# A change to a kernel

A Trainium2 kernel in Tile. Each change is traced through the code before it is run; then its result is given, and at the end why.

## The inputs

From the reference program:

~~~python
D_MODEL = 2048
BATCH = 1
SEQ = 256
DEPTH = 1
HEAD_DIM = 128
NSA_HEADS = 8
NSA_KV_HEADS = 2
CMP_LEN = 32
CMP_STRIDE = 16
CMP_HIDDEN = 2 * HEAD_DIM
SEL_BLOCK = 64
SEL_TOP_N = 16
NSA_WINDOW = 512
NSA_Q_CHUNK = 64
SWA_HEADS = 8
SWA_KV_HEADS = 2
SWA_WINDOW = 128
MOBA_HEADS = 8
MOBA_KV_HEADS = 2
MOBA_BLOCK = 256
MOBA_TOP_K = 3
MOBA_Q_CHUNK = 16
BAND_BLOCK = 128
N_BUCKETS = 32
BUCKET_MAX_DIST = 128
TOTAL_HEADS = NSA_HEADS + SWA_HEADS + MOBA_HEADS
N_BRANCHES = 3
MIX_WIDTH = NSA_HEADS * HEAD_DIM
D_FF = 4 * D_MODEL
RMS_EPS = 1e-6
NEG_INF = -1e30
FORCE_SCORE = 1e30
TINY = 1e-30
SPLIT_POINTS = tuple(int(v) for v in np.cumsum(SPLIT_SIZES)[:-1])
D_IN = sum(SPLIT_SIZES)
MEM_LEN = 256
EPS = 1e-6
POOL_WINDOWS = (2, 4, 8, 16)
POOL_GROUP_DIM = D_MODEL // 8
POOL_DIM = POOL_GROUP_DIM * len(POOL_WINDOWS)
HGRN_DK = 128
HGRN_DV = 128
HGRN_HEADS = D_MODEL // 256
HGRN_DIM = HGRN_HEADS * HGRN_DK
MIX_DIM = POOL_DIM + HGRN_DIM
IN_DIM = POOL_DIM + 4 * HGRN_DIM
def setup_inputs(seed=0):
    out = dict(first_inputs(seed))
    for name, value in second_inputs(seed + 1).items():
        if name != "x":
            out[name + "_2"] = value
    return out
def setup_inputs(seed=0):
    import zlib
    import numpy as np
    out = dict(_drawn_inputs(seed))
    spreads = {}
    factors = {'cmp_pos': 2.849,
     'swa_sinks': 8.0,
     'norm_mix': 7.232,
     'pool_scale_2': 3.863,
     'hgrn_norm_2': 8.0,
     'norm_xattn_2': 6.613,
     'norm_mem_2': 4.675,
     'norm_final_2': 7.973,
     'norm_mlp': 3.277,
     'norm_ffn_2': 8.0}
    for name, (base, spread) in spreads.items():
        noise = np.random.default_rng([zlib.crc32(name.encode()), seed]).standard_normal(out[name].shape)
        drawn = base * np.exp(spread * noise) if base else spread * noise
        out[name] = jnp.asarray(drawn.astype(out[name].dtype))
    for name, factor in factors.items():
        out[name] = (out[name] * factor).astype(out[name].dtype)
    return out
~~~

## The kernel

This version passes the check below. Parts that the changes do not touch are left out, as marked.

~~~python
import math
from contextlib import ExitStack
import numpy as np
import concourse.bass as bass
import concourse.tile as tile
from concourse import mybir
F32 = mybir.dt.float32
F32R = mybir.dt.float32r
I32 = mybir.dt.int32
U8 = mybir.dt.uint8
AF = mybir.ActivationFunctionType
ALU = mybir.AluOpType
AX = mybir.AxisListType
PSUM = bass.MemoryType.PSUM
DRAM = bass.MemoryType.DRAM
D = 2048
S = 256
P = 128
HD = 128
KK = 2
CB = 512
EPS = 1e-6
TINY = 1e-30
NEG = -1e30
N_LEVELS = 8
def _blocks(w, cols=None):
    w = np.asarray(w)
    k, n = w.shape
    w = w.reshape(k // (P * KK), KK, P, n // CB, CB)
    return np.ascontiguousarray(w.transpose(3, 0, 2, 1, 4))
def _col(v):
    v = np.asarray(v).reshape(-1)
    return np.ascontiguousarray(v.reshape(-1, P).T)
def _nat(x):
    return np.ascontiguousarray(np.asarray(x).reshape(2, P, -1).transpose(1, 0, 2))
def _trans(x):
    x = np.asarray(x).reshape(S, -1).T
    return np.ascontiguousarray(x.reshape(-1, P, S).transpose(1, 0, 2))
def _bucket(dist):
    n = np.maximum(dist, 0)
    ratio = np.log(np.maximum(n, 1).astype(np.float32) / np.float32(16)) / np.float32(math.log(8.0))
    large = np.minimum(16 + (ratio * np.float32(16)).astype(np.int32), 31)
    return np.where(n < 16, n, large)
# ... lines 44 to 78 left out
    band = np.zeros((4, S, S), f)
# ... lines 80 to 82 left out
        band[g] = ((d >= 0) & (d < w)).astype(f) / cnt[None, :] - (d == 0).astype(f)
# ... lines 84 to 88 left out
def _prepare(i):
# ... lines 90 to 105 left out
    w1 = g["cmp_w1"][0].reshape(2, 8, 4, P, 256)
# ... lines 107 to 126 left out
    a["router"] = np.ascontiguousarray(r.reshape(16, P, 20).transpose(1, 0, 2))
    a["w_gate"] = np.stack([_blocks(g["w_gate_2"][0, e])[0] for e in range(16)])
    a["w_up"] = np.stack([_blocks(g["w_up_2"][0, e])[0] for e in range(16)])
    a["w_down"] = np.stack([_blocks(g["w_down_2"][0, e]) for e in range(16)])
    a.update(_constants())
    return a
class Operand:
    def __init__(self, alloc, kt, name, n=S):
        self.per = 1024 // n
        self.hi = [alloc([self.per, n], F32R, name + "h") for _ in range(kt // self.per)]
        self.lo = [alloc([self.per, n], F32R, name + "l") for _ in range(kt // self.per)]
    def at(self, k, ts):
        g, j = divmod(k, self.per)
        return self.hi[g][:, j, ts], self.lo[g][:, j, ts]
    def group(self, k0, n, ts):
        g, j = divmod(k0, self.per)
        return self.hi[g][:, j:j + n, ts], self.lo[g][:, j:j + n, ts]
def tile_model(ctx, tc, A, out, dbg=None, upto=99):
    nc = tc.nc
    sb = ctx.enter_context(tc.tile_pool(name="sb", bufs=1))
    ps = ctx.enter_context(tc.tile_pool(name="ps", bufs=1, space=PSUM))
    dr = ctx.enter_context(tc.tile_pool(name="dr", bufs=1, space=DRAM))
    V, SC, G, T = nc.vector, nc.scalar, nc.gpsimd, nc.tensor
    N_RAW, N_HI, N_LO, N_S4, N_S2 = 6, 3, 3, 33, 9
    def s4(shape, dt=F32, name="s4"):
        return sb.tile([P] + shape, dt, tag="S4", bufs=N_S4, name=name)
    def s2(shape, dt=F32, name="s2"):
        assert int(np.prod(shape)) <= 512
        return sb.tile([P] + shape, dt, tag="S2", bufs=N_S2, name=name)
    def tiny(shape, dt=F32, name="tn", bufs=16):
        assert int(np.prod(shape)) <= 8
        return sb.tile([P] + shape, dt, tag="tiny", bufs=bufs, name=name)
    def keep(shape, name, dt=F32, p=P):
        return sb.tile([p] + shape, dt, tag="k_" + name, name=name)
    def const(name, eng=None, dt=F32):
        a = A[name]
        t = sb.tile(list(a.shape), dt, tag="k_" + name, name=name)
        (eng or nc.gpsimd).dma_start(t, a)
        return t
    def acc(name="acc"):
        return ps.tile([P, CB], F32, tag="acc", bufs=4, name=name)
    def misc(name="ms", dt=F32):
        return ps.tile([P, CB], dt, tag="ms", bufs=4, name=name)
    def bc(ap, n):
        return ap.unsqueeze(len(ap.shape)).to_broadcast(list(ap.shape) + [n])
    def row_all(name, off, n):
        a = A[name]
        return bass.AP(tensor=a.tensor, offset=a.offset + off, ap=[[0, P], [1, n]])
    def dump(name, ap):
        if dbg is not None and name in dbg:
            nc.sync.dma_start(dbg[name], ap)
    def wtile(src, shape, eng=None):
        raw = sb.tile([P] + shape, F32, tag="raw", bufs=N_RAW, name="raw")
        (eng or nc.sync).dma_start(raw, src)
        hi = sb.tile([P] + shape, F32R, tag="whi", bufs=N_HI, name="whi")
        SC.copy(hi, raw)
        lo = sb.tile([P] + shape, F32R, tag="wlo", bufs=N_LO, name="wlo")
        V.tensor_sub(lo, raw, hi.bitcast(F32))
        return hi, lo
    def mm3(o, x, wh, wl, first, last):
        xh, xl = x
        T.matmul(o, xh, wh, start=first, stop=False)
        T.matmul(o, xh, wl, start=False, stop=False)
        T.matmul(o, xl, wh, start=False, stop=last)
    TS = [slice(0, P), slice(P, 2 * P)]
    def dense_block(x, kt, src):
        p = [acc(), acc()]
        for kq in range(kt // KK):
            wh, wl = wtile(src[kq], [KK, CB])
            for k in range(KK):
                kk = kq * KK + k
                for t in range(2):
                    mm3(p[t], x.at(kk, TS[t]), wh[:, k], wl[:, k], kk == 0, kk == kt - 1)
        return p
    def split(dst, src, scale=None):
        h, l = dst
        if scale is None:
            SC.copy(h, src)
            V.tensor_sub(l, src, h.bitcast(F32))
        else:
            SC.mul(h, src, scale)
            V.scalar_tensor_tensor(l, src, scale, h.bitcast(F32), op0=ALU.mult, op1=ALU.subtract)
    def transposed(nat, n=4, mk=None):
        p = (mk or misc)("tp")
        for j in range(n):
            T.transpose(p[:, j * P:(j + 1) * P], nat[:, j * P:(j + 1) * P], ident)
        return p[:, :n * P].rearrange("p (j t) -> p j t", j=n)
    def operand(kt, name):
        return Operand(s4, kt, name)
    def norm_operand(dst, k0, t, nat, gain):
        p = transposed(nat)
        y = s2([4, P], name="gx")
        V.tensor_mul(y, p, bc(gain[:, k0:k0 + 4], P))
        split(dst.group(k0, 4, TS[t]), y)
    def sumsq(ss, t, j, src):
        sq = s2([CB], name="sq")
        SC.activation(sq, src, AF.Square, accum_out=ss[:, t, j:j + 1])
    def rstd_of(ss, n, name, m=2):
        v = keep([m], "rsv" + name)
        V.tensor_reduce(v, ss, op=ALU.add, axis=AX.X)
        return rstd_from(v, n, name, m)
    def rstd_from(v, n, name, m=2):
        r = keep([m], "rsr" + name)
        q = keep([m], "rsq" + name)
        V.tensor_scalar(v, v, 1.0 / n, EPS, op0=ALU.mult, op1=ALU.add)
        G.tensor_tensor(r, v, mhalf[:, 0:1].to_broadcast([P, m]), op=ALU.pow)
        V.tensor_mul(q, r, r)
        V.tensor_mul(q, q, v)
        V.tensor_scalar(q, q, -0.5, 1.5, op0=ALU.mult, op1=ALU.add)
        V.tensor_mul(r, r, q)
        return r
    def times(r, c, name):
        y = keep([r.shape[1]], name)
        V.tensor_scalar(y, r, c, None, op0=ALU.mult)
        return y
    gain1 = const("norm_mix", nc.sync)
    ident = const("c_ident")
# ... lines 244 to 246 left out
    for c in range(4):
        cs = slice(4 * c, 4 * c + 4)
        xt = s4([4, S], name="xt")
        nc.sync.dma_start(xt, A["x_tr"][:, cs])
        V.tensor_mul(xt, xt, bc(gain1[:, cs], S))
        split(h1.group(4 * c, 4, slice(0, S)), xt)
    def gated(tiles, after):
        for tl in tiles:
            flat = tl.rearrange("p a b -> p (a b)") if len(tl.shape) == 3 else tl
            V.tensor_copy(flat[:, 0:1], after)
    def load_nat(name, eng, after=None):
        ts = []
        for nb in range(4):
            x = s4([2, CB], name="xn")
            if after is not None:
                gated([x], after)
            eng.dma_start(x, A[name][:, :, nb * CB:(nb + 1) * CB])
            ts.append(x)
        return ts
    def stats(tiles, name):
        ss = keep([2, 4], "ss" + name)
        for nb in range(4):
            for t in range(2):
                sumsq(ss, t, nb, tiles[nb][:, t])
        return rstd_of(ss, D, name)
    r1 = stats(load_nat("x_nat", nc.gpsimd), "n1")
    rq = times(r1, HD ** -0.5, "rq")
    rh = times(r1, 0.5, "rh")
    relb = const("rel_bias")
    oneh, mrow, brow = [s2([CB], name="b%d" % j) for j in range(3)]
    nc.gpsimd.dma_start(oneh[:32], A["c_onehot"])
    nc.gpsimd.dma_start(mrow[:24], A["c_maskrow"])
    pb = misc("pb")
    T.matmul(pb[:24, :], relb, oneh[:32], start=True, stop=True)
    V.tensor_add(brow[:24], pb[:24, :], mrow[:24])
    bdr = dr.tile([24, CB], F32, name="bdr")
    nc.gpsimd.dma_start(bdr, brow[:24])
    def bias_tile(h0, nh=4, j0=0, n=S):
        b = s4([nh, n], name="bias")
        src = bass.AP(tensor=bdr.tensor, offset=bdr.offset + h0 * CB + 384 - j0 - n, ap=[[1, P], [CB, nh], [1, n]])
        nc.gpsimd.dma_start(b, src)
        return b
    def backward(b, h0, nh, c, n, step=1):
        base = b[:, h0, c:c + 1]
        return bass.AP(tensor=base.tensor, offset=base.offset,
                       ap=[list(base.ap[0]), [b.shape[2], nh], [-step, n]])
    def evac_nat(p, scale, mk=None):
        y = s2([CB], name="nat")
        SC.mul(y, p, scale)
        return y
    def block_T(p, dst, j0, scale):
        for t in range(2):
            tp = transposed(evac_nat(p[t], scale[:, t:t + 1]))
            V.tensor_copy(dst[:, j0:j0 + 4, TS[t]], tp)
    def evac_block(p, scale, name):
        y = s4([2, CB], name=name)
        for t in range(2):
            SC.mul(y[:, t], p[t], scale[:, t:t + 1])
        return y
    W = A["w_in"]
    akT = s4([4, S], name="akT")
    block_T(dense_block(h1, 16, W[0]), akT, 0, r1)
    def q_blocks(w, name):
        qs = []
        for j in range(2):
            q = s4([4, S], name=name)
            block_T(dense_block(h1, 16, w[j]), q, 0, rq)
            qs.append(q)
        return qs
    aqT = q_blocks(W[1:3], "aqT")
# ... lines 317 to 330 left out
    V.tensor_scalar(agate, agate, 0.5, 0.5, op0=ALU.mult, op1=ALU.add)
# ... lines 332 to 352 left out
        pc = acc("pc")
# ... lines 354 to 373 left out
        po = misc("po")
# ... lines 375 to 388 left out
    def probs(qT, h0, kT, bias, t, gate=None, sink=None):
        nh = 4 if t == 0 else 2
        nk = P * (t + 1)
        Ps = []
        for b in range(4 // nh):
            hl = b * nh
            hh = h0 + hl
            sp = misc("sp")
            sv = sp.rearrange("p (h k) -> p h k", h=nh)
            for j in range(nh):
                T.matmul(sv[:, j], qT[:, hl + j, TS[t]], kT[:, :nk], start=True, stop=True)
            L = s2([nh, nk], name="L")
            V.tensor_add(L, sv, backward(bias, hl, nh, nk - 1, nk))
            nm = tiny([nh], name="nm")
            V.tensor_reduce(nm, L, op=ALU.max, axis=AX.X, negate=True)
            if sink is not None:
                V.tensor_tensor(nm, nm, sink[0][:, hh:hh + nh], op=ALU.min)
            sm = tiny([nh], name="sm")
            for j in range(nh):
                SC.activation(L[:, j], L[:, j], AF.Exp, bias=nm[:, j:j + 1], accum_out=sm[:, j:j + 1])
            if sink is not None:
                e = tiny([nh], name="es")
                V.tensor_add(e, sink[1][:, hh:hh + nh], nm)
                SC.activation(e, e, AF.Exp)
                V.tensor_add(sm, sm, e)
            V.tensor_scalar(sm, sm, TINY, None, op0=ALU.max)
            V.reciprocal(sm, sm)
            if gate is not None:
                V.tensor_mul(sm, sm, gate[:, hh:hh + nh])
            V.tensor_mul(L, L, bc(sm, nk))
            Ps.append(L)
        pt = s4([t + 1, CB], name="PT")
        for kb in range(t + 1):
            tp = misc("tp")
            for j in range(4):
                T.transpose(tp[:, j * P:(j + 1) * P], Ps[j // nh][:, j % nh, kb * P:(kb + 1) * P], ident)
            SC.copy(pt[:, kb], tp)
        return pt
    def pv(o, pt, v, t, first, last):
        for kb in range(t + 1):
            T.matmul(o, v[:, kb], pt[:, kb], start=first and kb == 0, stop=last and kb == t)
    def as4(p):
        return p.rearrange("p (j t) -> p j t", j=4)
    biases = [bias_tile(0), bias_tile(4)]
# ... lines 433 to 435 left out
    for t in range(2):
# ... lines 437 to 440 left out
        L = s2([8, 16], name="Lc")
# ... lines 442 to 444 left out
        for kv in range(2):
# ... lines 446 to 450 left out
        V.tensor_reduce(nm, Lv, op=ALU.max, axis=AX.X)
# ... lines 452 to 455 left out
        V.tensor_reduce(sm, Lv, op=ALU.add, axis=AX.X)
        V.tensor_scalar(sm, sm, TINY, None, op0=ALU.max)
# ... lines 458 to 460 left out
        tp = misc("tpc")
        T.transpose(tp[:, :P], L.rearrange("p a b -> p (a b)"), ident)
        V.tensor_copy(ptc[:, t], tp[:, :P])
    for kv in range(2):
        h0 = 4 * kv
        for t in range(2):
            psel = probs(aqT[kv], h0, akT[:, kv], biases[kv], t, gate=agate[:, t, 1:24:3])
            pwin = probs(aqT[kv], h0, akT[:, 2 + kv], biases[kv], t, gate=agate[:, t, 2:24:3])
            o = misc("o")
            pv(o, psel, av[:, :, kv * P:(kv + 1) * P], t, True, False)
            pv(o, pwin, av[:, :, 256 + kv * P:256 + (kv + 1) * P], t, False, False)
            for j in range(4):
                T.matmul(o[:, j * P:(j + 1) * P], Vz[:, h0 + j], ptc[:, t], start=False, stop=j == 3)
            split(bra.group(h0, 4, TS[t]), as4(o))
    if dbg and "bra" in dbg:
        dump_op(nc, dbg["bra"], bra)
    if upto <= 1:
        return
    snk = keep([8], "snk")
    nc.gpsimd.dma_start(snk, row_all("sinks", 0, 8))
    nsnk = keep([8], "nsnk")
    V.tensor_scalar(nsnk, snk, -1.0, None, op0=ALU.mult)
    def plain_branch(w, h_off, name, sink=None):
        p = dense_block(h1, 16, w[0])
        kT = s4([2, S], name=name + "kT")
        v = s4([2, S], name=name + "v")
        for t in range(2):
            y = s2([S], name="nat")
            SC.mul(y, p[t][:, :S], r1[:, t:t + 1])
            SC.mul(v[:, t], p[t][:, S:], r1[:, t:t + 1])
            V.tensor_copy(kT[:, :, TS[t]], transposed(y, 2))
        qT = q_blocks(w[1:3], name + "q")
        op = operand(8, name)
        for kv in range(2):
            bias = bias_tile(h_off + 4 * kv)
            for t in range(2):
                pp = probs(qT[kv], 4 * kv, kT[:, kv], bias, t, sink=sink)
                o = misc("o")
                pv(o, pp, v[:, :, kv * P:(kv + 1) * P], t, True, True)
                split(op.group(4 * kv, 4, TS[t]), as4(o))
        return op
    brb = plain_branch(W[5:8], 8, "brb", sink=(nsnk, snk))
    brc = plain_branch(W[8:11], 16, "brc")
    for n, op in (("brb", brb), ("brc", brc)):
        if dbg and n in dbg:
            dump_op(nc, dbg[n], op)
    if upto <= 2:
        return
    mixed = [s4([2, CB], name="mixed") for _ in range(4)]
    mixT = None
    for m, op in enumerate((bra, brb, brc)):
        if m == 2:
            mixT = operand(16, "mixT")
        for nb in range(4):
            pg = dense_block(h1, 16, W[11 + 4 * m + nb])
            gate = []
            for t in range(2):
                g = s2([CB], name="mg")
                SC.activation(g, pg[t], AF.Tanh, scale=rh[:, t:t + 1])
                gate.append(g)
            py = dense_block(op, 8, A["w_branch"][m, nb])
            for t in range(2):
                if m == 0:
                    V.scalar_tensor_tensor(mixed[nb][:, t], gate[t], 1.0, py[t], op0=ALU.add, op1=ALU.mult)
                else:
                    V.scalar_tensor_tensor(gate[t], gate[t], 1.0, py[t], op0=ALU.add, op1=ALU.mult)
                    V.tensor_add(mixed[nb][:, t], mixed[nb][:, t], gate[t])
# ... lines 528 to 536 left out
    def residual_block(nb, p, ss, h, gain):
        for t in range(2):
            V.tensor_add(x[nb][:, t], x[nb][:, t], p[t])
            finish_block(nb, t, ss, h, gain)
    def finish_block(nb, t, ss, h, gain):
        sumsq(ss, t, nb, x[nb][:, t])
        norm_operand(h, 4 * nb, t, x[nb][:, t], gain)
    def dump_x(name):
        if dbg and name in dbg:
            for nb in range(4):
                nc.sync.dma_start(dbg[name][:, :, nb * CB:(nb + 1) * CB], x[nb])
    ss2 = keep([2, 4], "ss2")
    for nb in range(4):
# ... lines 550 to 554 left out
    def mlp_in(c):
        hid = operand(16, "hid")
        for nb in range(4):
            p = dense_block(h2, 16, A["w_mlp_in"][4 * c + nb])
            for t in range(2):
                y = s2([CB], name="hn")
                SC.activation(y, p[t], AF.Relu, scale=r2[:, t:t + 1])
                V.tensor_mul(y, y, y)
                split(hid.group(4 * nb, 4, TS[t]), transposed(y))
        return hid
    gain3 = const("norm_mix_2")
    h3 = None
    ssa, ssb = keep([2, 4], "ssa"), keep([2, 4], "ssb")
    hids = [mlp_in(0)]
    for c in range(4):
        if c < 3:
            hids.append(mlp_in(c + 1))
        if c == 3:
            h3 = operand(16, "h3")
        for nb in range(4):
            if c == 3:
                gf = s2([CB], name="gf")
                nc.gpsimd.dma_start(gf, row_all("norm_final_row", nb * CB, CB))
            p = dense_block(hids[c], 16, A["w_mlp_out"][c, nb])
            for t in range(2):
                xt = x[nb][:, t]
                V.tensor_add(xt, xt, p[t])
                if c == 3:
                    sumsq(ssa, t, nb, xt)
                    V.tensor_mul(xt, xt, gf)
                    sumsq(ssb, t, nb, xt)
                    norm_operand(h3, 4 * nb, t, xt, gain3)
    ra = rstd_of(ssa, D, "na")
    vb = keep([2], "vb")
    V.tensor_reduce(vb, ssb, op=ALU.add, axis=AX.X)
    V.tensor_mul(vb, vb, ra)
    V.tensor_mul(vb, vb, ra)
    rab = rstd_from(vb, D, "nb")
    V.tensor_mul(rab, rab, ra)
    dump_x("x2")
    if upto <= 5:
        return
    W = A["w_in_2"]
    rab_h = times(rab, 0.5, "rab_h")
    one = keep([1], "one")
    V.memset(one, 1.0)
    lev = s4([8, P], F32R, name="lev")
    lev8 = s2([4, P], F32R, name="lev8")
    for dst, k0 in ((lev, 0), (lev8, 8)):
        n = dst.shape[1]
        raw = s4([n, P], name="levraw")
        gated([raw], rab[:, 0:1])
        nc.gpsimd.dma_start(raw, A["c_levels"][:, k0:k0 + n])
        SC.copy(dst, raw)
    lmask = keep([N_LEVELS, P], "lmask", U8)
    lmf = s4([N_LEVELS, P], name="lmf")
    gated([lmf], rab[:, 0:1])
    nc.gpsimd.dma_start(lmf, A["c_levelmask"])
    V.tensor_copy(lmask, lmf)
    hgn = keep([P], "hgn")
    nc.gpsimd.dma_start(hgn, row_all("hgrn_norm_2", 0, P))
    mixT2 = operand(16, "mixT2")
    def hgrn_half(hb):
        l0, d, lm = [s2([CB], name="lb%d" % j) for j in range(3)]
        nc.gpsimd.dma_start(l0, row_all("hgrn_lb", hb * CB, CB))
        nc.gpsimd.dma_start(d, row_all("hgrn_lb", 1024 + hb * CB, CB))
        V.tensor_sub(d, d, l0)
        V.scalar_tensor_tensor(l0, d, -1.0, d, op0=ALU.mult, op1=ALU.max)
        SC.activation(l0, l0, AF.Exp, scale=-1.0)
        SC.activation(l0, l0, AF.Ln, bias=one)
        V.scalar_tensor_tensor(l0, d, 0.0, l0, op0=ALU.max, op1=ALU.add)
        V.tensor_sub(lm, d, l0)
        def b2(ap):
            return ap.unsqueeze(1).to_broadcast([P, 2, CB])
        f = evac_block(dense_block(h3, 16, W[2 + hb]), rab, "f")
        a = s4([2, CB], name="a")
        b = s4([2, CB], name="b")
        V.scalar_tensor_tensor(a, f, -1.0, f, op0=ALU.mult, op1=ALU.max)
        SC.activation(a, a, AF.Exp, scale=-1.0)
        SC.activation(a, a, AF.Ln, bias=one)
        V.scalar_tensor_tensor(a, f, 0.0, a, op0=ALU.min, op1=ALU.subtract)
        V.tensor_sub(f, a, f)
        V.tensor_add(f, f, b2(lm))
        SC.activation(f, f, AF.Exp)
        V.tensor_add(a, a, b2(d))
        V.scalar_tensor_tensor(b, a, -1.0, a, op0=ALU.mult, op1=ALU.max)
        SC.activation(b, b, AF.Exp, scale=-1.0)
        SC.activation(b, b, AF.Ln, bias=one)
        V.scalar_tensor_tensor(a, a, 0.0, b, op0=ALU.max, op1=ALU.add)
        V.tensor_sub(a, a, b2(l0))
        lf = (s4([2, CB], F32R, name="lfh"), s4([2, CB], F32R, name="lfl"))
        split(lf, a)
        def silu2(p, name):
            y = s4([2, CB], name=name)
            for t in range(2):
                th = s2([CB], name="th")
                SC.activation(th, p[t], AF.Tanh, scale=rab_h[:, t:t + 1])
                SC.mul(y[:, t], p[t], rab[:, t:t + 1])
                V.scalar_tensor_tensor(y[:, t], th, 1.0, y[:, t], op0=ALU.add, op1=ALU.mult)
            return y
        q = silu2(dense_block(h3, 16, W[hb]), "q")
        qT = s4([4, S], name="qT")
# ... lines 657 to 665 left out
        for h in range(4):
# ... lines 667 to 670 left out
            for t in range(2):
                E = s4([8, P], name="E")
# ... lines 673 to 686 left out
                for half in range(2):
                    sp = misc("hs")
                    for j in range(4):
                        l = 4 * half + j
                        lhs, rhs = (kt, qt) if l == 0 else (E[:, l], E[:, l])
                        T.matmul(sp[:, j * P:(j + 1) * P], lhs, rhs, start=True, stop=True)
                    for j in range(4):
                        V.copy_predicated(sc[:, t], lmask[:, 4 * half + j], sp[:, j * P:(j + 1) * P])
            sp = misc("ho")
            T.matmul(sp[:, :P], E0[0][:, 0], E0[1][:, 0], start=True, stop=True)
            V.tensor_copy(sc[:, 2], sp[:, :P])
            po = misc("o")
            T.matmul(po[:, 0:P], sc[:, 0], v[:, 0, hd], start=True, stop=True)
            T.matmul(po[:, P:2 * P], sc[:, 1], v[:, 1, hd], start=True, stop=False)
            T.matmul(po[:, P:2 * P], sc[:, 2], v[:, 0, hd], start=False, stop=True)
            for t in range(2):
                V.tensor_copy(o2[t][:, h], po[:, t * P:(t + 1) * P])
        for t in range(2):
            sq = s2([4, P], name="sq")
# ... lines 706 to 708 left out
            r = rstd_from(vs, P, "h%d%d" % (hb, t), 4)
            V.tensor_mul(o2[t], o2[t], as4(g[:, t]))
            V.tensor_mul(o2[t], o2[t], bc(r, P))
            split(mixT2.group(8 + 4 * hb, 4, TS[t]), transposed(o2[t].rearrange("p a b -> p (a b)")), 0.5)
    for hb in range(2):
        hgrn_half(hb)
    u = [evac_block(dense_block(h3, 16, W[8 + j]), rab, "u") for j in range(2)]
    pws = keep([8], "pws")
    nc.gpsimd.dma_start(pws, A["pool_scale_2"])
    for g in range(4):
        band = s2([2, S], name="band")
        nc.gpsimd.dma_start(band, A["c_band"][:, :, g])
        pw = s2([2, S], name="pw")
        nc.gpsimd.dma_start(pw, A["pool_w"][:, g])
        pp = misc("pp")
        for c in range(2):
            cc = 2 * (g % 2) + c
            for s in range(2):
                T.matmul(pp[:, c * S:(c + 1) * S], u[g // 2][:, s, cc * P:(cc + 1) * P], band[:, s],
                         start=s == 0, stop=s == 1)
        pT = s2([2, S], name="pT")
        V.tensor_copy(pT.rearrange("p a b -> p (a b)"), pp)
        po = misc("po")
        for dd in range(2):
            for c in range(2):
                T.matmul(po[:, dd * S:(dd + 1) * S], pw[:, c, dd * P:(dd + 1) * P], pT[:, c], start=c == 0, stop=c == 1)
        for dd in range(2):
            k = 2 * g + dd
            h, l = mixT2.at(k, slice(0, S))
            split((h, l), po[:, dd * S:(dd + 1) * S], pws[:, k:k + 1])
    if dbg and "mixT2" in dbg:
        dump_op(nc, dbg["mixT2"], mixT2)
    if upto <= 6:
        return
# ... lines 743 to 745 left out
    for nb in range(4):
        p = dense_block(mixT2, 16, A["w_out_2"][nb])
        for t in range(2):
            V.scalar_tensor_tensor(x[nb][:, t], x[nb][:, t], ra[:, t:t + 1], p[t], op0=ALU.mult, op1=ALU.add)
            finish_block(nb, t, ss5, h5, gain5)
    r5 = rstd_of(ss5, D, "n5")
# ... lines 752 to 768 left out
    oT = operand(16, "oT")
    for j in range(4):
        kT = s4([4, S], name="xkT")
        block_T(dense_block(memh, 16, A["xwk"][j]), kT, 0, rm)
        v = evac_block(dense_block(memh, 16, A["xwv"][j]), rm, "xv")
        qT = s4([4, S], name="xqT")
        block_T(dense_block(h5, 16, A["xwq"][j]), qT, 0, r5q)
        sp = misc("xs")
        for t in range(2):
            for k in range(4):
                T.matmul(sp[:, t * S:(t + 1) * S], qT[:, k, TS[t]], kT[:, k], start=k == 0, stop=k == 3)
        sv = sp.rearrange("p (t m) -> p t m", t=2)
        nm, sm = tiny([2], name="nm"), tiny([2], name="sm")
        V.tensor_reduce(nm, sv, op=ALU.max, axis=AX.X, negate=True)
        L = s2([2, S], name="xL")
        for t in range(2):
            SC.activation(L[:, t], sv[:, t], AF.Exp, bias=nm[:, t:t + 1], accum_out=sm[:, t:t + 1])
        V.reciprocal(sm, sm)
        V.tensor_mul(L, L, bc(sm, S))
        tp = misc("tp")
        for mb in range(2):
            for t in range(2):
                T.transpose(tp[:, mb * S + t * P:mb * S + (t + 1) * P], L[:, t, mb * P:(mb + 1) * P], ident)
        pT = s2([2, S], name="xPT")
        V.tensor_copy(pT.rearrange("p a b -> p (a b)"), tp)
        for b in range(2):
            po = misc("xo")
            for dd in range(2):
                d0 = (2 * b + dd) * P
                for mb in range(2):
                    T.matmul(po[:, dd * S:(dd + 1) * S], v[:, mb, d0:d0 + P], pT[:, mb], start=mb == 0, stop=mb == 1)
            split(oT.group(4 * j + 2 * b, 2, slice(0, S)), po.rearrange("p (a b) -> p a b", a=2))
    gain6 = const("norm_ffn_col")
    wr = s2([16, 20], name="wr")
    gated([wr], r5[:, 0:1])
    nc.gpsimd.dma_start(wr, A["router"])
    ss6 = keep([2, 4], "ss6")
    prt = [misc("prt%d" % t) for t in range(2)]
    for nb in range(4):
        p = dense_block(oT, 16, A["xwo"][nb])
        for t in range(2):
            xt = x[nb][:, t]
            V.tensor_add(xt, xt, p[t])
            sumsq(ss6, t, nb, xt)
            y = s2([4, P], name="gx")
            V.tensor_mul(y, transposed(xt), bc(gain6[:, 4 * nb:4 * nb + 4], P))
            for j in range(4):
                k = 4 * nb + j
                T.matmul(prt[t][:, :20], y[:, j], wr[:, k], start=k == 0, stop=k == 15)
    r6 = rstd_of(ss6, D, "n6")
    dump_x("x4")
    if upto <= 8:
        return
    hn = []
    for nb in range(4):
        gr = s2([CB], name="gr")
        nc.gpsimd.dma_start(gr, row_all("norm_ffn_2_row", nb * CB, CB))
        y = s4([2, CB], name="hn")
        hi = s4([2, CB], F32R, name="hnh")
        for t in range(2):
            V.scalar_tensor_tensor(y[:, t], x[nb][:, t], r6[:, t:t + 1], gr, op0=ALU.mult, op1=ALU.mult)
        lo = s4([2, CB], F32R, name="hnl")
        if dbg and "h" in dbg:
            nc.sync.dma_start(dbg["h"][:, :, nb * CB:(nb + 1) * CB], y)
        split((hi, lo), y)
        hn.append((hi, lo))
    def small(shape, name):
        return keep(shape, "rt_" + name)
    down4 = const("c_down4")
    before = const("c_before")
    iota = const("c_iota")
    ones = keep([P], "ones")
    V.memset(ones, 1.0)
    dn = down4.unsqueeze(1).to_broadcast([P, 2, 4])
    def first_max(z, name):
        m = small([2], name + "m")
        V.tensor_reduce(m, z, op=ALU.max, axis=AX.X)
        o = small([2, 4], name + "o")
        V.tensor_tensor(o, z, bc(m, 4), op=ALU.is_equal)
        V.tensor_mul(o, o, dn)
        f = small([2], name + "f")
        V.tensor_reduce(f, o, op=ALU.max, axis=AX.X)
        V.tensor_tensor(o, o, bc(f, 4), op=ALU.is_equal)
        return m, o
    lg = small([2, 20], "lg")
    for t in range(2):
        V.tensor_scalar(lg[:, t], prt[t][:, :20], r6[:, t:t + 1], None, op0=ALU.mult)
    gm4, gs4 = small([2], "gm"), small([2], "gs")
    pg = small([2, 4], "pg")
    V.tensor_reduce(gm4, lg[:, :, 0:4], op=ALU.max, axis=AX.X)
    V.tensor_sub(pg, lg[:, :, 0:4], bc(gm4, 4))
    SC.activation(pg, pg, AF.Exp)
    V.tensor_reduce(gs4, pg, op=ALU.add, axis=AX.X)
    V.reciprocal(gs4, gs4)
    V.tensor_mul(pg, pg, bc(gs4, 4))
    ptop, oh = first_max(pg, "g")
    le = small([2, 4, 4], "le")
    V.tensor_mul(le, lg[:, :, 4:20].rearrange("p t (g e) -> p t g e", g=4), bc(oh, 4))
    sel = small([2, 4], "sel")
    V.tensor_reduce(sel, le.rearrange("p t g e -> p t e g"), op=ALU.add, axis=AX.X)
    v1, oh1 = first_max(sel, "a")
    V.scalar_tensor_tensor(sel, oh1, NEG, sel, op0=ALU.mult, op1=ALU.add)
    v2, oh2 = first_max(sel, "b")
    e2, w1 = small([2], "e2"), small([2], "w1")
    V.tensor_sub(e2, v2, v1)
    SC.activation(e2, e2, AF.Exp)
    V.tensor_scalar(w1, e2, 1.0, None, op0=ALU.add)
    V.reciprocal(w1, w1)
    V.tensor_mul(w1, w1, ptop)
    V.tensor_scalar(w1, w1, 0.5, None, op0=ALU.mult)
    V.tensor_mul(e2, e2, w1)
    comb = small([2, 4], "comb")
    V.tensor_mul(oh1, oh1, bc(w1, 4))
    V.tensor_mul(oh2, oh2, bc(e2, 4))
    V.tensor_add(comb, oh1, oh2)
    pr = misc("pr")
    T.matmul(pr[:, 0:4], before, oh[:, 0], start=True, stop=True)
    T.matmul(pr[:, 4:8], before, oh[:, 1], start=True, stop=False)
    T.matmul(pr[:, 4:8], ones, oh[:, 0], start=False, stop=True)
    T.matmul(pr[:, 8:12], ones, oh[:, 0], start=True, stop=False)
    T.matmul(pr[:, 8:12], ones, oh[:, 1], start=False, stop=True)
    rk4, rank = small([2, 4], "rk4"), small([2], "rank")
    V.tensor_mul(rk4, pr[:, 0:8].rearrange("p (t g) -> p t g", t=2), oh)
    V.tensor_reduce(rank, rk4, op=ALU.add, axis=AX.X)
    def group_round(slot0, member, weights):
        Pm = s2([2, P], F32R, name="Pm")
        for t in range(2):
            V.tensor_scalar(Pm[:, t], iota[:, slot0:slot0 + P], rank[:, t:t + 1], member[:, t],
                            op0=ALU.is_equal, op1=ALU.mult)
        tp = acc("tp")
        for t in range(2):
            T.transpose(tp[:, TS[t]], Pm[:, t].bitcast(F32), ident)
        PT = s2([2, P], F32R, name="PmT")
        V.tensor_copy(PT.rearrange("p a b -> p (a b)"), tp[:, :S])
        pc = acc("pc")
        for t in range(2):
            T.matmul(pc[:, :4], Pm[:, t].bitcast(F32), comb[:, t], start=t == 0, stop=t == 1)
        cs = tiny([4], name="cs")
        V.tensor_copy(cs, pc[:, :4])
        hg = Operand(s4, 16, "hg", P)
        for b in range(4):
            for part in range(2):
                pg = acc("pg")
                for j in range(4):
                    for t in range(2):
                        T.matmul(pg[:, j * P:(j + 1) * P], hn[b][part][:, t, j * P:(j + 1) * P], Pm[:, t],
                                 start=t == 0, stop=t == 1)
                dst = hg.group(4 * b, 4, slice(0, P))[part]
                if part == 0:
                    SC.copy(dst, as4(pg))
                else:
                    V.tensor_copy(dst, as4(pg))
        ya = [misc("ya") for _ in range(4)]
        ALLP = slice(0, P)
        for e in range(4):
            wg, wu, wd, eng = weights(e)
            pp = []
            for w in (wg, wu):
                p = acc("gu")
                for kq in range(8):
                    wh, wl = wtile(w[kq], [KK, CB], eng)
                    for k in range(KK):
                        kk = kq * KK + k
                        mm3(p, hg.at(kk, ALLP), wh[:, k], wl[:, k], kk == 0, kk == 15)
                pp.append(p)
            sg, hid = s2([CB], name="sg"), s2([CB], name="hid")
            SC.activation(sg, pp[0], AF.Tanh, scale=0.5)
            V.scalar_tensor_tensor(hid, sg, 1.0, pp[0], op0=ALU.add, op1=ALU.mult)
            V.scalar_tensor_tensor(hid, hid, cs[:, e:e + 1], pp[1], op0=ALU.mult, op1=ALU.mult)
            hh, hl = s2([4, P], F32R, name="hh"), s2([4, P], F32R, name="hl")
            split((hh, hl), transposed(hid, 4, acc))
            for nb in range(4):
                for kq in range(2):
                    wh, wl = wtile(wd[nb, kq], [KK, CB], eng)
                    for k in range(KK):
                        kk = kq * KK + k
                        mm3(ya[nb], (hh[:, kk], hl[:, kk]), wh[:, k], wl[:, k],
                            e == 0 and kk == 0, e == 3 and kk == 3)
        for nb in range(4):
            yh, yl = s2([CB], F32R, name="yh"), s2([CB], F32R, name="yl")
            split((yh, yl), ya[nb])
            for t in range(2):
                po = acc("un")
                T.matmul(po, PT[:, t], yh, start=True, stop=False)
                T.matmul(po, PT[:, t], yl, start=False, stop=True)
                V.tensor_add(x[nb][:, t], x[nb][:, t], po)
    for g in range(4):
        group_round(0, oh[:, :, g:g + 1],
                    lambda e: (A["w_gate"][4 * g + e], A["w_up"][4 * g + e], A["w_down"][4 * g + e], nc.sync))
    over, osum = small([4], "over"), small([2], "osum")
    V.tensor_scalar(over, pr[:, 8:12], 128.0, None, op0=ALU.is_gt)
    V.tensor_reduce(osum[:, 0:1], over, op=ALU.add, axis=AX.X)
    gi = small([4], "gi")
    V.tensor_scalar(gi, down4, -1.0, 4.0, op0=ALU.mult, op1=ALU.add)
    V.tensor_mul(gi, gi, over)
    V.tensor_reduce(osum[:, 1:2], gi, op=ALU.add, axis=AX.X)
    oint = keep([2], "rt_oint", I32)
    V.tensor_copy(oint, osum)
    mem4, member = small([2, 4], "mem4"), small([2, 1], "member")
    V.tensor_mul(mem4, oh, over.unsqueeze(1).to_broadcast([P, 2, 4]))
    V.tensor_reduce(member[:, :, 0], mem4, op=ALU.add, axis=AX.X)
    any_over = nc.values_load(oint[0:1, 0:1], min_val=0, max_val=1)
    which = nc.values_load(oint[0:1, 1:2], engines=(mybir.EngineType.Activation,), min_val=0, max_val=3)
    with tc.If(any_over > 0):
        def dyn(name, e):
            w = A[name][bass.ds(which * 4 + e, 1)]
            return w.rearrange("a b c p k n -> (a b) c p k n") if len(w.shape) == 6 else w.rearrange(
                "a b p k n -> (a b) p k n")
        group_round(P, member, lambda e: (dyn("w_gate", e), dyn("w_up", e), dyn("w_down", e), nc.scalar))
    dump_x("x5")
    ss7 = keep([2, 4], "ss7")
    for nb in range(4):
        for t in range(2):
            sumsq(ss7, t, nb, x[nb][:, t])
    r7 = rstd_of(ss7, D, "n7")
    for nb in range(4):
        gr = s2([CB], name="gr")
        gated([gr], ss6[:, 0, 0:1])
        nc.gpsimd.dma_start(gr, row_all("norm_final_2_row", nb * CB, CB))
        for t in range(2):
            xt = x[nb][:, t]
            V.scalar_tensor_tensor(xt, xt, r7[:, t:t + 1], gr, op0=ALU.mult, op1=ALU.mult)
            nc.sync.dma_start(out[TS[t], nb * CB:(nb + 1) * CB], xt)
def dump_op(nc, dst, op):
    n = len(op.hi)
    for g in range(n):
        nc.sync.dma_start(dst[0, :, g * op.per:(g + 1) * op.per], op.hi[g].bitcast(F32))
        nc.sync.dma_start(dst[1, :, g * op.per:(g + 1) * op.per], op.lo[g].bitcast(F32))
def _launch(inputs, build):
    import concourse.bacc as _bacc
    import concourse.tile as _tile
    from concourse.bass_utils import run_bass_kernel_spmd as _run
    arrays = {f"in_{k}": v for k, v in _prepare(inputs).items()}
    nc = _bacc.Bacc("TRN2", target_bir_lowering=False, num_devices=1)
    A = {k[3:]: nc.dram_tensor(k, v.shape, mybir.dt.from_np(v.dtype), kind="ExternalInput").ap()
         for k, v in arrays.items()}
    out = nc.dram_tensor("out", (S, D), F32, kind="ExternalOutput").ap()
# ... lines 1006 to 1009 left out
def kernel(**inputs):
    return _launch(inputs, tile_model)
~~~

## The check

Each version is built for the chip and then run in the instruction-level simulator with its race detector on. The run must end, and the outputs must be finite and agree with the reference within bounds. A version can fail by a data race, a semaphore race, a deadlock, NaN or inf, wrong values, a read of memory that it has not written, or a refusal by the build. The simulator fills memory that was never written with NaN and refuses most reads of bytes that still belong to an earlier tile. Tile gives a tile its slot at its first write; tiles of one tag take their slots in the order in which the code first writes them, while other ready work may be reordered; a deadlock over slots is found when the kernel is built. The race detector takes semaphore waits and drains, with what follows from them, as order. Queue order serves between TensorE's matmuls and transposes, except in the row-tile case below; on another engine it does not order a compute instruction's write after an earlier compute instruction's read, whatever the distance. It also counts as data races, when nothing orders them, two engines on one PSUM bank and 32-partition quadrant, reads included; two matmuls from different row tiles of one tiling mode into one bank and quadrant; and two Pool instructions in which different Q7 cores both read or both write the same 16 partitions, the cores being counted from each operand's start partition. A wait on an engine's compute instruction covers its earlier compute instructions. Most reads of SBUF or PSUM bytes last written under another tensor's name are refused, padding included.

## Change 1, to the kernel above

~~~diff
--- before.py
+++ after.py
@@ -147,12 +147,16 @@
     ps = ctx.enter_context(tc.tile_pool(name="ps", bufs=1, space=PSUM))
     dr = ctx.enter_context(tc.tile_pool(name="dr", bufs=1, space=DRAM))
     V, SC, G, T = nc.vector, nc.scalar, nc.gpsimd, nc.tensor
-    N_RAW, N_HI, N_LO, N_S4, N_S2 = 6, 3, 3, 33, 9
+    N_RAW, N_HI, N_LO, N_S4, N_S2 = 6, 4, 4, 29, 10
+    N_GATHER = 4
     def s4(shape, dt=F32, name="s4"):
         return sb.tile([P] + shape, dt, tag="S4", bufs=N_S4, name=name)
     def s2(shape, dt=F32, name="s2"):
         assert int(np.prod(shape)) <= 512
         return sb.tile([P] + shape, dt, tag="S2", bufs=N_S2, name=name)
+    def s1(shape, dt=F32, name="s1"):
+        assert int(np.prod(shape)) <= 256
+        return sb.tile([P] + shape, dt, tag="S1", bufs=4, name=name)
     def tiny(shape, dt=F32, name="tn", bufs=16):
         assert int(np.prod(shape)) <= 8
         return sb.tile([P] + shape, dt, tag="tiny", bufs=bufs, name=name)
@@ -281,8 +285,10 @@
     V.tensor_add(brow[:24], pb[:24, :], mrow[:24])
     bdr = dr.tile([24, CB], F32, name="bdr")
     nc.gpsimd.dma_start(bdr, brow[:24])
-    def bias_tile(h0, nh=4, j0=0, n=S):
+    def bias_tile(h0, nh=4, j0=0, n=S, after=None):
         b = s4([nh, n], name="bias")
+        if after is not None:
+            gated([b], after)
         src = bass.AP(tensor=bdr.tensor, offset=bdr.offset + h0 * CB + 384 - j0 - n, ap=[[1, P], [CB, nh], [1, n]])
         nc.gpsimd.dma_start(b, src)
         return b
@@ -492,7 +498,7 @@
         qT = q_blocks(w[1:3], name + "q")
         op = operand(8, name)
         for kv in range(2):
-            bias = bias_tile(h_off + 4 * kv)
+            bias = bias_tile(h_off + 4 * kv, after=qT[kv][:, 0, 0:1])
             for t in range(2):
                 pp = probs(qT[kv], 4 * kv, kT[:, kv], bias, t, sink=sink)
                 o = misc("o")
@@ -574,6 +580,7 @@
         for nb in range(4):
             if c == 3:
                 gf = s2([CB], name="gf")
+                gated([gf], hids[3].hi[nb].bitcast(F32)[:, 0, 0:1])
                 nc.gpsimd.dma_start(gf, row_all("norm_final_row", nb * CB, CB))
             p = dense_block(hids[c], 16, A["w_mlp_out"][c, nb])
             for t in range(2):
@@ -616,6 +623,7 @@
     mixT2 = operand(16, "mixT2")
     def hgrn_half(hb):
         l0, d, lm = [s2([CB], name="lb%d" % j) for j in range(3)]
+        gated([l0, d], rab[:, 0:1])
         nc.gpsimd.dma_start(l0, row_all("hgrn_lb", hb * CB, CB))
         nc.gpsimd.dma_start(d, row_all("hgrn_lb", 1024 + hb * CB, CB))
         V.tensor_sub(d, d, l0)
@@ -717,8 +725,9 @@
     nc.gpsimd.dma_start(pws, A["pool_scale_2"])
     for g in range(4):
         band = s2([2, S], name="band")
+        pw = s2([2, S], name="pw")
+        gated([band, pw], u[g // 2][:, 0, 0:1])
         nc.gpsimd.dma_start(band, A["c_band"][:, :, g])
-        pw = s2([2, S], name="pw")
         nc.gpsimd.dma_start(pw, A["pool_w"][:, g])
         pp = misc("pp")
         for c in range(2):
@@ -800,18 +809,26 @@
             split(oT.group(4 * j + 2 * b, 2, slice(0, S)), po.rearrange("p (a b) -> p a b", a=2))
     gain6 = const("norm_ffn_col")
     wr = s2([16, 20], name="wr")
-    gated([wr], r5[:, 0:1])
+    gated([wr], oT.hi[0].bitcast(F32)[:, 0, 0:1])
     nc.gpsimd.dma_start(wr, A["router"])
     ss6 = keep([2, 4], "ss6")
+    hn = []
     prt = [misc("prt%d" % t) for t in range(2)]
     for nb in range(4):
         p = dense_block(oT, 16, A["xwo"][nb])
+        gr = s2([CB], name="gr")
+        gated([gr], oT.hi[nb].bitcast(F32)[:, 0, 0:1])
+        nc.gpsimd.dma_start(gr, row_all("norm_ffn_2_row", nb * CB, CB))
+        hn.append((s4([2, CB], F32R, name="hnh"), s4([2, CB], F32R, name="hnl")))
         for t in range(2):
             xt = x[nb][:, t]
             V.tensor_add(xt, xt, p[t])
             sumsq(ss6, t, nb, xt)
             y = s2([4, P], name="gx")
             V.tensor_mul(y, transposed(xt), bc(gain6[:, 4 * nb:4 * nb + 4], P))
+            yn = s2([CB], name="gn")
+            V.tensor_mul(yn, xt, gr)
+            split((hn[nb][0][:, t], hn[nb][1][:, t]), yn)
             for j in range(4):
                 k = 4 * nb + j
                 T.matmul(prt[t][:, :20], y[:, j], wr[:, k], start=k == 0, stop=k == 15)
@@ -819,19 +836,6 @@
     dump_x("x4")
     if upto <= 8:
         return
-    hn = []
-    for nb in range(4):
-        gr = s2([CB], name="gr")
-        nc.gpsimd.dma_start(gr, row_all("norm_ffn_2_row", nb * CB, CB))
-        y = s4([2, CB], name="hn")
-        hi = s4([2, CB], F32R, name="hnh")
-        for t in range(2):
-            V.scalar_tensor_tensor(y[:, t], x[nb][:, t], r6[:, t:t + 1], gr, op0=ALU.mult, op1=ALU.mult)
-        lo = s4([2, CB], F32R, name="hnl")
-        if dbg and "h" in dbg:
-            nc.sync.dma_start(dbg["h"][:, :, nb * CB:(nb + 1) * CB], y)
-        split((hi, lo), y)
-        hn.append((hi, lo))
     def small(shape, name):
         return keep(shape, "rt_" + name)
     down4 = const("c_down4")
@@ -875,12 +879,15 @@
     V.tensor_scalar(w1, e2, 1.0, None, op0=ALU.add)
     V.reciprocal(w1, w1)
     V.tensor_mul(w1, w1, ptop)
-    V.tensor_scalar(w1, w1, 0.5, None, op0=ALU.mult)
+    r6h, r62 = times(r6, 0.5, "r6h"), small([2], "r62")
+    V.tensor_mul(r62, r6, r6h)
+    V.tensor_mul(w1, w1, r62)
     V.tensor_mul(e2, e2, w1)
-    comb = small([2, 4], "comb")
+    comb = small([2, 5], "comb")
     V.tensor_mul(oh1, oh1, bc(w1, 4))
     V.tensor_mul(oh2, oh2, bc(e2, 4))
-    V.tensor_add(comb, oh1, oh2)
+    V.tensor_add(comb[:, :, 0:4], oh1, oh2)
+    V.tensor_copy(comb[:, :, 4], r6h)
     pr = misc("pr")
     T.matmul(pr[:, 0:4], before, oh[:, 0], start=True, stop=True)
     T.matmul(pr[:, 4:8], before, oh[:, 1], start=True, stop=False)
@@ -890,36 +897,48 @@
     rk4, rank = small([2, 4], "rk4"), small([2], "rank")
     V.tensor_mul(rk4, pr[:, 0:8].rearrange("p (t g) -> p t g", t=2), oh)
     V.tensor_reduce(rank, rk4, op=ALU.add, axis=AX.X)
-    def group_round(slot0, member, weights):
-        Pm = s2([2, P], F32R, name="Pm")
-        for t in range(2):
-            V.tensor_scalar(Pm[:, t], iota[:, slot0:slot0 + P], rank[:, t:t + 1], member[:, t],
-                            op0=ALU.is_equal, op1=ALU.mult)
-        tp = acc("tp")
-        for t in range(2):
-            T.transpose(tp[:, TS[t]], Pm[:, t].bitcast(F32), ident)
-        PT = s2([2, P], F32R, name="PmT")
-        V.tensor_copy(PT.rearrange("p a b -> p (a b)"), tp[:, :S])
-        pc = acc("pc")
-        for t in range(2):
-            T.matmul(pc[:, :4], Pm[:, t].bitcast(F32), comb[:, t], start=t == 0, stop=t == 1)
-        cs = tiny([4], name="cs")
-        V.tensor_copy(cs, pc[:, :4])
-        hg = Operand(s4, 16, "hg", P)
-        for b in range(4):
-            for part in range(2):
+    def gather(slot0, members):
+        n = len(members)
+        N = n * P
+        sel = [(s2 if n <= 4 else s4)([n, P], F32R, name="Pm") for _ in range(2)]
+        for t in range(2):
+            for m, member in enumerate(members):
+                V.tensor_scalar(sel[t][:, m], iota[:, slot0:slot0 + P], rank[:, t:t + 1], member[:, t],
+                                op0=ALU.is_equal, op1=ALU.mult)
+        per = 1024 // N
+        hi = [s4([per, N], F32R, name="hgh") for _ in range(16 // per)]
+        lo = [s4([per, N], F32R, name="hgl") for _ in range(16 // per)]
+        kb = CB // N
+        for k0 in range(0, 16, kb):
+            for part, op in ((0, hi), (1, lo)):
                 pg = acc("pg")
-                for j in range(4):
+                for j in range(kb):
+                    b, c = divmod(k0 + j, 4)
                     for t in range(2):
-                        T.matmul(pg[:, j * P:(j + 1) * P], hn[b][part][:, t, j * P:(j + 1) * P], Pm[:, t],
-                                 start=t == 0, stop=t == 1)
-                dst = hg.group(4 * b, 4, slice(0, P))[part]
+                        T.matmul(pg[:, j * N:(j + 1) * N], hn[b][part][:, t, c * P:(c + 1) * P],
+                                 sel[t].rearrange("p a b -> p (a b)"), start=t == 0, stop=t == 1)
+                dst = op[k0 // per][:, k0 % per:k0 % per + kb].rearrange("p a b -> p (a b)")
                 if part == 0:
-                    SC.copy(dst, as4(pg))
+                    SC.copy(dst, pg)
                 else:
-                    V.tensor_copy(dst, as4(pg))
+                    V.tensor_copy(dst, pg)
+        got = []
+        for m in range(n):
+            tp = acc("tp")
+            for t in range(2):
+                T.transpose(tp[:, TS[t]], sel[t][:, m].bitcast(F32), ident)
+            back = s1([2, P], F32R, name="back")
+            V.tensor_copy(back.rearrange("p a b -> p (a b)"), tp[:, :S])
+            pc = acc("pc")
+            for t in range(2):
+                T.matmul(pc[:, :5], sel[t][:, m].bitcast(F32), comb[:, t], start=t == 0, stop=t == 1)
+            cs = tiny([5], name="cs")
+            V.tensor_copy(cs, pc[:, :5])
+            ms = slice(m * P, (m + 1) * P)
+            got.append((lambda k, ms=ms: (hi[k // per][:, k % per, ms], lo[k // per][:, k % per, ms]), cs, back))
+        return got
+    def experts(hg, cs, back, weights, last=False):
         ya = [misc("ya") for _ in range(4)]
-        ALLP = slice(0, P)
         for e in range(4):
             wg, wu, wd, eng = weights(e)
             pp = []
@@ -929,10 +948,10 @@
                     wh, wl = wtile(w[kq], [KK, CB], eng)
                     for k in range(KK):
                         kk = kq * KK + k
-                        mm3(p, hg.at(kk, ALLP), wh[:, k], wl[:, k], kk == 0, kk == 15)
+                        mm3(p, hg(kk), wh[:, k], wl[:, k], kk == 0, kk == 15)
                 pp.append(p)
             sg, hid = s2([CB], name="sg"), s2([CB], name="hid")
-            SC.activation(sg, pp[0], AF.Tanh, scale=0.5)
+            SC.activation(sg, pp[0], AF.Tanh, scale=cs[:, 4:5])
             V.scalar_tensor_tensor(hid, sg, 1.0, pp[0], op0=ALU.add, op1=ALU.mult)
             V.scalar_tensor_tensor(hid, hid, cs[:, e:e + 1], pp[1], op0=ALU.mult, op1=ALU.mult)
             hh, hl = s2([4, P], F32R, name="hh"), s2([4, P], F32R, name="hl")
@@ -949,12 +968,15 @@
             split((yh, yl), ya[nb])
             for t in range(2):
                 po = acc("un")
-                T.matmul(po, PT[:, t], yh, start=True, stop=False)
-                T.matmul(po, PT[:, t], yl, start=False, stop=True)
+                T.matmul(po, back[:, t], yh, start=True, stop=False)
+                T.matmul(po, back[:, t], yl, start=False, stop=True)
                 V.tensor_add(x[nb][:, t], x[nb][:, t], po)
-    for g in range(4):
-        group_round(0, oh[:, :, g:g + 1],
-                    lambda e: (A["w_gate"][4 * g + e], A["w_up"][4 * g + e], A["w_down"][4 * g + e], nc.sync))
+    def static(g):
+        return lambda e: (A["w_gate"][4 * g + e], A["w_up"][4 * g + e], A["w_down"][4 * g + e], nc.sync)
+    for g0 in range(0, 4, N_GATHER):
+        got = gather(0, [oh[:, :, g:g + 1] for g in range(g0, g0 + N_GATHER)])
+        for g in range(g0, g0 + N_GATHER):
+            experts(*got[g - g0], static(g))
     over, osum = small([4], "over"), small([2], "osum")
     V.tensor_scalar(over, pr[:, 8:12], 128.0, None, op0=ALU.is_gt)
     V.tensor_reduce(osum[:, 0:1], over, op=ALU.add, axis=AX.X)
@@ -974,7 +996,8 @@
             w = A[name][bass.ds(which * 4 + e, 1)]
             return w.rearrange("a b c p k n -> (a b) c p k n") if len(w.shape) == 6 else w.rearrange(
                 "a b p k n -> (a b) p k n")
-        group_round(P, member, lambda e: (dyn("w_gate", e), dyn("w_up", e), dyn("w_down", e), nc.scalar))
+        got = gather(P, [member])
+        experts(*got[0], lambda e: (dyn("w_gate", e), dyn("w_up", e), dyn("w_down", e), nc.scalar))
     dump_x("x5")
     ss7 = keep([2, 4], "ss7")
     for nb in range(4):
@@ -983,7 +1006,7 @@
     r7 = rstd_of(ss7, D, "n7")
     for nb in range(4):
         gr = s2([CB], name="gr")
-        gated([gr], ss6[:, 0, 0:1])
+        gated([gr], got[0][1][:, 0:1])
         nc.gpsimd.dma_start(gr, row_all("norm_final_2_row", nb * CB, CB))
         for t in range(2):
             xt = x[nb][:, t]
~~~

### Trace

1. The hunks in order.
- Pool depths: `whi` and `wlo` go from 3 to 4, S4 from 33 to 29, S2 from 9 to 10; new tag S1 with 4 slots.
- `gated` writes are added before the DMAs into `bias`, `gf`, `l0`, `d`, `band`, `pw`; the gate of `wr` moves to `oT.hi[0]`.
- `hn` (8 S4 tiles) moves into the `xwo` loop without `r6`; new S2 tiles `gr`, `yn`.
- `r6` is folded into `w1`; `comb` grows to 5 columns.
- `group_round` splits into `gather` and `experts`; four groups are gathered at once.
- `got` is reassigned inside `tc.If`.
- The last `gr` is gated on `got[0][1][:, 0:1]`.

2. SBUF space per partition. The change is `whi` +4 KiB, `wlo` +4 KiB, S4 -16 KiB, S2 +2 KiB, S1 +4 KiB, net -2 KiB, against a few dozen bytes for `r6h`, `r62` and `comb`. `sel` is `[4, P]`, 512 elements, inside the `s2` assert; `back` has 256, `cs` has 5. Space does not grow.

3. Do 29 S4 slots hold the attention part? An operand of 16 k-tiles at n=256 has per=4, so 8 tiles; one of 8 k-tiles has 4.
- In `brc`: `h1` 8, `bra` 4, `brb` 4, `kT`, `v`, two `qT`, `op` up to 4, `bias` 1 or 2, `PT` 1 or 2. The ceiling is about 28.
- Merge: `h1` 8, branches 12, `mixed` 4 give 24. At m=2 `bra` and `brb` are dead, so 8+4+4 plus `mixT` 8 is 24.
Both fit on the printed lines.

4. The MLP loop. `x` is taken as four S4 tiles; its allocation is left out. At c=0: `x` 4, `h2` 8, `hids[0]` 8, `hids[1]` 8 give 28. At c=1 `hids[0]` is dead when `hids[2]` is written, 28 again. At c=2 the same. At c=3 `h2` is dead: `x` 4, `hids[3]` 8, `h3` 8 give 20. The peak of 28 leaves one slot.

5. `hgrn_half` is partly left out, so its count cannot be closed. The printed long-lived tiles are `x` 4, `h3` 8, `lev` 1, and 4 of `mixT2` in the second half, 17. With `f`, `lf` 2, `q`, `qT`, `v`, `g`, `E`, `E0` the sum stays in the upper twenties at most. Cross-attention: `x` 4, `h5` 8, `memh` 8, `oT` 6 by j=3, with `kT`, `v`, `qT` gives 29 while `qT` is being written, if `memh` is a 16-tile operand. After the `xwv` block of j=3 `memh` is dead, which frees 8 before `qT` is written; the count there is 28 with `kT` and `v`. At j=2 it is 20+4+3=27, and `oT` is written after `kT` and `qT` die. No overflow follows from what is printed.

6. The `xwo` loop and `gather`. `x` 4, `oT` 8, `hn` 8 give 20. In `gather(0, ...)` n=4, N=512, per=2, so `hi` and `lo` are 8 tiles each: `x` 4, `hn` 8, 16 give 28. `hn` stays live for the `If`. Inside the `If`, n=1, per=8, 4 tiles, and the first 16 are dead. `back` takes 4 of 4 S1 slots; all are released by the un-permute matmuls before the fifth. The four `cs` tiles sit in 16 `tiny` slots.

7. The gates. Each source is written earlier in program order: `qT[kv]` by `q_blocks`, `hids[3].hi[nb]` by `mlp_in(3)` at c=2, `u[g // 2]` by `evac_block`, `oT.hi[nb]` for nb 0..3 by the `split` of the j loop. The VectorE copy and the following DMA write the same tile, and Tile orders the two writes. The destinations are fp32 SBUF tiles.

8. S2 in the `xwo` loop: `wr`, `gr`, `sq`, `y`, `yn` are 5 of 10. In `experts`: `sg`, `hid`, `hh`, `hl`, `yh`, `yl`, with both `sel` dead after `gather`. PSUM `ms`: two `prt` and one `tp`, as before; `pr` is read by `over` after the four `ya` tiles of each `experts` call. That would be five live tiles in four slots by program order, yet the passing code has this count. It resolves because `over` depends only on `pr`, and ready work may be reordered, so `pr` is released early; `ya[3]` is first written late.

9. `gather` indices. For n=4, kb=1: k0=0 gives b=0, c=0, `dst` = `op[0][:, 0:1]`; k0=7 gives b=1, c=3, `op[3][:, 1:2]`; k0=15 gives b=3, c=3, `op[7][:, 1:2]`. Each matmul writes 512 columns, one bank, with `start=t == 0`. For n=1, kb=4: k0=4 writes `op[0][:, 4:8]`, k0=12 writes `op[1][:, 4:8]`. The four groups in one bank run one after another; a later start clears bits only, and the earlier group is finished. The reader `hi[k // per][:, k % per, ms]` matches both layouts.

10. The algebra. With G and U from the unnormalised `hn`, the true gate is r·G. The term is 0.5·rG·(1+tanh(rG/2))·rU·w. `scale=cs[:, 4:5]` carries `r6h` = r/2, and `r62` = r·r/2 replaces the 0.5. `e2` is multiplied by the new `w1`, so it carries the factor too. Empty slots get 0 everywhere and stay finite. The values agree.

11. The final gate. The lines are

`got = gather(P, [member])` inside `with tc.If(any_over > 0):`, and later `gated([gr], got[0][1][:, 0:1])`.

A `with` block opens no Python scope, so after it `got` is the list built in the branch. `got[0][1]` is the fifth `cs` tile. Its only writer is `V.tensor_copy(cs, pc[:, :5])`, traced inside the branch. The four reads `V.tensor_copy(flat[:, 0:1], after)` stand outside it and always run. The old source `ss6` was written unconditionally.

12. Is the branch taken? `over` is set where a group count in `pr[:, 8:12]` exceeds 128.0. There are 256 tokens over 4 groups, mean 64. One group would need more than half of the tokens. The factor 8.0 on `norm_ffn_2` scales all group logits of a token together through the gain and does not by itself tilt the argmax. The router preparation is partly left out. The likely case is `any_over` = 0.

13. With the branch skipped, the write of that `cs` never executes. The gate for nb=0 then reads column 0 of a `tiny` slot. The tag has been cycled many times by `nm`, `sm` and `es` in `probs`, far more than 16 tiles, so the bytes were last written under another tile's name. The check refuses such a read. That the DMA later overwrites `gr` does not help, since the read comes first.

14. Weighing. The slot counts peak at 28 or just below 29 on the printed lines; a slot deadlock in the hidden parts remains possible but is not shown. The Trainium skill does not say whether a tile first written in a conditional block may be read outside it, so a refusal by the build is not derived. The fault that the printed lines show is the unconditional read of a conditionally written `cs`. It is certain on every schedule when no group overflows. The forecast is a refused read at the first gate of the output loop.

Verdict before the run: it reads memory that it has not written, or goes out of bounds (chance of passing: 12 in 100).

### Result

The version read memory that it had not written, or went out of bounds.

~~~text
RuntimeError: Attempt to read data for sbuf tensor cs_23452 (id: 4305) accessed memory that's potentially conflicting with
  - nm_3008 (line 162, 
~~~

## Trying a fix

Step 13 found this fault. The refused `cs_23452` (id 4305) is the branch's `cs`, read by the final `gated([gr], ...)`; line 162 is the `return` in `tiny`, whose slot still holds `nm_3008`. The message is cut there. A separate name in the branch keeps the always-written `got`.

~~~diff
--- before.py
+++ after.py
@@ -997,6 +997,6 @@
             return w.rearrange("a b c p k n -> (a b) c p k n") if len(w.shape) == 6 else w.rearrange(
                 "a b p k n -> (a b) p k n")
-        got = gather(P, [member])
-        experts(*got[0], lambda e: (dyn("w_gate", e), dyn("w_up", e), dyn("w_down", e), nc.scalar))
+        spill = gather(P, [member])
+        experts(*spill[0], lambda e: (dyn("w_gate", e), dyn("w_up", e), dyn("w_down", e), nc.scalar))
     dump_x("x5")
     ss7 = keep([2, 4], "ss7")
~~~

After the patch `got[0][1]` is the `cs` of group 0 from the unconditional gather, written whether or not the branch runs. Its life now reaches past the `If`, so five `cs` tiles can be live in 16 `tiny` slots, with no new tile and no added space. The refused read lies near the end of the kernel, so little remains that could hide a second fault; a late race or a value mismatch is the remaining risk. Chance of passing: 87 in 100.

The patched version passed the check.

The patched version passed, and by the code the gate now reads a value written on every path; it was not run on a chip. The patch cures the fault and takes no other part of the change back. It gives up only the gate's wait on the branch's gather. "five `cs` tiles can be live" is an overcount: the static experts finish with theirs before the branch writes its own, so four is the most.

## Why change 1 failed

The deciding rule is the check's: most reads of SBUF or PSUM bytes last written under another tensor's name are refused, this VectorE copy's included, even where the value is never used. Before the change, `ss6[:, 0, 0:1]`, written on every path, protected the gate.

By the code, the stale value lands in column 0 of `gr`, which the following DMA overwrites in full before any use, so the output values would be unharmed (not run on a chip).

The trace in hindsight. Steps 11 and 13 decided it. The run also shows that the build accepts the read and that the branch was skipped, since a taken branch would have written all five columns of its `cs`; step 12 could only call this likely, as the router preparation is partly left out.

Step 5 is false in "the count there is 28": with `memh` dead at j=3 the count is 4+8+6+3 = 21; 28 is the count before `memh` dies, with `kT` and `v`. Its "4 of `mixT2` in the second half, 17" is an overcount while `f`, `lf` and `q` are live: `group(8, ...)` of the first half fills one `hi` and one `lo` tile, so the sum is 15 until the second half's own `split`. Steps 4 and 5 rested on left-out allocations of `x`, `memh` and parts of `hgrn_half`; the patched version keeps 29 S4 slots and passes, which settles the slot deadlock left open in step 14.

To carry over. When a change reassigns a Python name inside `tc.If` and uses it after the block, check whether the tile it now names is written only in the branch; a gate that merely orders a DMA still counts as a read.
